# A change to a kernel

A Trainium2 kernel in Tile for eight cores. Each change is traced through the code before it is run; then its result is given, and at the end why.

## The inputs

From the reference program:

~~~python
D_MODEL = 1024
BATCH = 1
SEQ = 2048
DEPTH = 1
CHUNK = 64
N_META = 16
D_MIX = 2 * D_MODEL
SB_WIDTH = D_MIX // 2
SB_HEAD_DIM = 64
SB_HEADS = SB_WIDTH // SB_HEAD_DIM
SB_QBLOCK = 128
SSD_WIDTH = D_MIX - SB_WIDTH
SSD_HEAD_DIM = 64
SSD_HEADS = SSD_WIDTH // SSD_HEAD_DIM
SSD_GROUPS = 2
SSD_HEADS_PER_GROUP = SSD_HEADS // SSD_GROUPS
SSD_STATE = 128
SSD_CONV = 4
SSD_XBC = SSD_WIDTH + 2 * SSD_GROUPS * SSD_STATE
IN_WIDTHS = (SB_WIDTH, SB_WIDTH, SB_WIDTH, SB_WIDTH, SSD_WIDTH, SSD_XBC, SSD_HEADS)
D_IN = sum(IN_WIDTHS)
EPS = 1e-5
DT_MIN = 1e-3
DT_MAX = 1e-1
kernel_name = "hybrid_stickbreak_ssd_block"
_drawn_inputs = setup_float32
def setup_float32(seed: int = 0) -> dict:
    key = jax.random.key(0)
    ks = jax.random.split(key, 13)
    nrm = jax.random.normal
    x = nrm(ks[0], (BATCH, SEQ, D_MODEL), jnp.float32)
    meta_tokens = nrm(ks[1], (N_META, D_MODEL), jnp.float32)
    norm_w = 1.0 + 0.02 * nrm(ks[2], (DEPTH, D_MODEL), jnp.float32)
    w_in = nrm(ks[3], (DEPTH, D_MODEL, D_IN), jnp.float32) * D_MODEL ** -0.5
    conv_w = nrm(ks[4], (DEPTH, SSD_CONV, SSD_XBC), jnp.float32) * SSD_CONV ** -0.5
    conv_b = 0.02 * nrm(ks[5], (DEPTH, SSD_XBC), jnp.float32)
    dt0 = jnp.exp(jax.random.uniform(ks[6], (DEPTH, SSD_HEADS), jnp.float32,
                                     minval=math.log(DT_MIN), maxval=math.log(DT_MAX)))
    dt_bias = dt0 + jnp.log(-jnp.expm1(-dt0))
    a_log = jnp.log(jax.random.uniform(ks[7], (DEPTH, SSD_HEADS), jnp.float32, minval=1.0, maxval=16.0))
    d_skip = 1.0 + 0.1 * nrm(ks[8], (DEPTH, SSD_HEADS), jnp.float32)
    sb_norm_w = 1.0 + 0.02 * nrm(ks[9], (DEPTH, SB_WIDTH), jnp.float32)
    ssd_norm_w = 1.0 + 0.02 * nrm(ks[10], (DEPTH, SSD_WIDTH), jnp.float32)
    w_out = nrm(ks[11], (DEPTH, D_MIX, D_MODEL), jnp.float32) * D_MIX ** -0.5
    final_norm_w = 1.0 + 0.02 * nrm(ks[12], (D_MODEL,), jnp.float32)
    return {"x": x, "meta_tokens": meta_tokens, "norm_w": norm_w, "w_in": w_in,
            "conv_w": conv_w, "conv_b": conv_b, "dt_bias": dt_bias, "a_log": a_log,
            "d_skip": d_skip, "sb_norm_w": sb_norm_w, "ssd_norm_w": ssd_norm_w,
            "w_out": w_out, "final_norm_w": final_norm_w}
def setup_float32(seed=0):
    import zlib
    import numpy as np
    out = dict(_drawn_inputs(seed))
    spreads = {}
    factors = {'meta_tokens': 2.964,
     'conv_b': 3.799,
     'sb_norm_w': 5.717,
     'ssd_norm_w': 5.745,
     'final_norm_w': 2.892}
    for name, (base, spread) in spreads.items():
        noise = np.random.default_rng([zlib.crc32(name.encode()), seed]).standard_normal(out[name].shape)
        drawn = base * np.exp(spread * noise) if base else spread * noise
        out[name] = jnp.asarray(drawn.astype(out[name].dtype))
    for name, factor in factors.items():
        out[name] = (out[name] * factor).astype(out[name].dtype)
    return out
def setup_inputs():
    return {k: jnp.asarray(v).astype(jnp.bfloat16) for k, v in setup_float32(0).items()}
~~~

## The kernel

This version passes the check below.

~~~python
from concourse import bass, mybir
E = mybir.EngineType
F = mybir.ActivationFunctionType
A = mybir.AluOpType
BF = mybir.dt.bfloat16
F32 = mybir.dt.float32
GROUPS = [list(range(8))]
EPS = 1e-5
CLAMP = float(2 ** 31)
def input_shard_spec():
    return {}
def kernel(tc, ins, outs):
    nc = tc.nc
    out = outs[0]
    x, meta = ins["x"], ins["meta_tokens"]
    w_in, w_out = ins["w_in"], ins["w_out"]
    pid = nc.partition_id()
    def mm(o, l, r, start, stop=True):
        nc.tensor.matmul(o, l, r, start=start, stop=stop, skip_group_check=True)
    with (
        tc.sbuf_pool(name="cst", bufs=1) as cst,
        tc.sbuf_pool(name="xp", bufs=1) as xp,
        tc.sbuf_pool(name="wk", bufs=2) as wk,
        tc.psum_pool(name="pz", bufs=3) as pz,
        tc.psum_pool(name="pf", bufs=2) as pf,
        tc.psum_pool(name="px", bufs=2) as px,
        tc.psum_pool(name="po", bufs=1) as po,
    ):
        from contextlib import ExitStack
        region = ExitStack()
        region.enter_context(tc.manual_schedule(engines={E.PE, E.Activation, E.DVE, E.Pool, E.SP}))
        def zbank():
            return pz.tile([128, 512], F32, name="z", tag="z")
        def bank(dt=F32, n=512):
            return pf.tile([128, n], dt, name="f", tag="f")
        turn = [0]
        def anyb():
            turn[0] += 1
            return zbank() if turn[0] % 5 < 3 else bank()
        defer = []
        wup = px.tile([128, 512], F32, name="wup", tag="X")
        U0, W0, C0 = 0, 36864, 36864 + 32768
        D0 = C0 + 16384
        E0 = D0 + 14720
        grp = pid // 4
        wv_in = w_in[0, :, :].rearrange("(k p) c -> p k c", p=128)
        mt = cst.tile([16, 1024], BF, name="mt")
        xres = cst.tile([128, 2, 1024], BF, name="xres")
        xt = [xp.tile([128, 1024], BF, name=f"xt{i}", offset=W0 + 2048 * i) for i in range(8)]
        nwb = cst.tile([128, 8], BF, name="nwb")
        nc.scalar.dma_start(out=mt[:], in_=meta[:, :])
        nc.scalar.dma_start(out=nwb[:], in_=ins["norm_w"][0, :].rearrange("(k p) -> p k", p=128))
        def wload(t, o, off, w):
            nc.sync.dma_start(out=t[:, :, o:o + w], in_=wv_in[:, :, bass.ds(off, w)])
        wk_t = cst.tile([128, 8, 128], BF, name="wk_t")
        wq_t = cst.tile([128, 8, 128], BF, name="wq_t")
        wv_t = cst.tile([128, 8, 128], BF, name="wv_t")
        wx_t = xp.tile([128, 8, 384], BF, name="wx_t", offset=E0)
        wg_t = xp.tile([128, 8, 258], BF, name="wg_t", offset=E0 + 6144)
        nc.sync.dma_start(out=xres[:, 1, :], in_=x[0, bass.ds(pid * 128 + 1024, 128), :])
        def xload(i):
            nc.sync.dma_start(out=xt[i][:], in_=x[0, 128 * i:128 * i + 128, :])
        for i in range(4):
            xload(i)
        wload(wk_t, 0, 1024 + pid * 128, 128)
        xload(4)
        xload(5)
        wload(wq_t, 0, pid * 128, 128)
        xload(6)
        xload(7)
        wload(wv_t, 0, 2048 + pid * 128, 128)
        wload(wx_t, 0, 5120 + pid * 128, 128)
        wload(wg_t, 0, 3072 + pid * 128, 128)
        wload(wg_t, 128, 4096 + pid * 128, 128)
        wload(wg_t, 256, 6656 + pid * 2, 2)
        cwb = cst.tile([128, 3, 4], BF, name="cwb")
        cbb = cst.tile([128, 3], BF, name="cbb")
        for i, off in enumerate([pid * 128, 1024 + grp * 128, 1280 + grp * 128]):
            nc.sync.dma_start(out=cwb[:, i, :], in_=ins["conv_w"][0, :, bass.ds(off, 128)].rearrange("a p -> p a"))
            nc.sync.dma_start(out=cbb[:, i:i + 1], in_=ins["conv_b"][0, bass.ds(off, 128)].unsqueeze(1))
        wload(wx_t, 128, 6144 + grp * 128, 128)
        wload(wx_t, 256, 6400 + grp * 128, 128)
        hv = cst.tile([128, 3, 2], BF, name="hv")
        for i, nm in enumerate(["dt_bias", "a_log", "d_skip"]):
            nc.sync.dma_start(out=hv[:, i, :], in_=ins[nm][0, bass.ds(pid * 2, 2)].partition_broadcast(128))
        nc.sync.dma_start(out=xres[:, 0, :], in_=x[0, bass.ds(pid * 128, 128), :])
        def const(name, val, sel=None, dt=BF, fill=0.0, n=128):
            t = cst.tile([128, n], dt, name=name)
            nc.gpsimd.memset(t[:], val)
            if sel is not None:
                op, base, cm, step = sel
                nc.gpsimd.affine_select(out=t[:], in_=t[:], compare_op=op, fill=fill, base=base,
                                        pattern=[[step, n]], channel_multiplier=cm)
            return t
        ident = const("ident", 1.0, (A.is_equal, 0, 1, -1))
        uT = xp.tile([128, 8, 2304], BF, name="uT", offset=U0)
        nc.gpsimd.memset(uT[:, :, 2064:2304], 0.0)
        zero = cst.tile([128, 512], BF, name="zero")
        nc.vector.memset(zero[:], 0.0)
        trA = const("trA", 1.0, (A.is_ge, 0, 1, -1))
        ntrA = const("ntrA", -1.0, (A.is_ge, 0, 1, -1))
        coA = const("coA", 1.0, (A.is_gt, 0, -1, 1))
        trS = const("trS", 1.0, (A.is_ge, 0, -1, 1))
        ones = const("ones", 1.0)
        negm = const("negm", 0.0, (A.is_ge, 0, -1, 1), fill=-1e30)
        kT = cst.tile([128, 2304], BF, name="kT")
        nc.gpsimd.memset(kT[:, 2064:2304], 0.0)
        qT = cst.tile([128, 2048], BF, name="qT")
        V = cst.tile([128, 9, 2, 128], BF, name="V")
        xr = xp.tile([128, 2067], BF, name="xr", offset=D0)
        nc.gpsimd.memset(xr[:, 0:3], 0.0)
        br = xp.tile([128, 2, 516], BF, name="br", offset=D0 + 4160)
        b0r = cst.tile([128, 19], BF, name="b0r")
        nc.gpsimd.memset(b0r[:, 0:3], 0.0)
        gz = cst.tile([128, 16, 256], BF, name="gz")
        dtr = cst.tile([128, 17, 2], F32, name="dtr")
        nc.gpsimd.memset(dtr[:], 0.0)
        wm = [cst.tile([128, 2, 128], BF, name=f"wm{h}") for h in range(2)]
        for h in range(2):
            nc.gpsimd.memset(wm[h][:], 0.0)
        cw = cst.tile([128, 3, 4], F32, name="cw")
        cb = cst.tile([128, 3], F32, name="cb")
        hvf = cst.tile([128, 3, 2], F32, name="hvf")
        cdg = cst.tile([128, 3, 4, 128], BF, name="cdg")
        sX = cst.tile([128, 2064], BF, name="sX")
        sB0 = cst.tile([128, 16], BF, name="sB0")
        sBo = cst.tile([128, 2, 512], BF, name="sBo")
        sBC = cst.tile([128, 4, 2, 512], BF, name="sBC")
        epst = cst.tile([128, 1], F32, name="epst")
        nc.vector.memset(epst[:], EPS)
        anchor = []
        def act(*a, **k):
            i_ = nc.scalar.activation(*a, **k)
            for p_ in anchor:
                tc.add_manual_dep(i_.ins, p_.ins.name,
                                  mybir.DependencyInfo(mybir.DependencyClass.NoSync, mybir.DependencyReason.DATA),
                                  reason="act tables")
            return i_
        def new_phase(table):
            return nc.scalar.preload_act_table_set(table)
        LE, SI = "natural_log_exp_and_others", "silu_and_others"
        new_phase(LE)
        def rstd_of(ssq, n, name, parts=128):
            l = wk.tile([128, n], F32, name=name + "l", tag="rsl%d" % n)
            r = wk.tile([128, n], F32, name=name + "r", tag="rsr%d" % n)
            act(l[:parts], ssq[:parts], F.Ln, scale=1.0 / 1024, bias=epst[:parts, 0:1])
            act(r[:parts], l[:parts], F.Exp, scale=-0.5)
            return r
        def sumsq(dst, src, eng, parts=128):
            if eng == 0:
                j = xp.tile([128, 1024], BF, name="junkA", offset=D0 + 10560)
                act(j[:parts], src, F.Square, accum_out=dst)
            else:
                j = xp.tile([128, 1024], BF, name="junkV", offset=D0 + 8448)
                nc.vector.scalar_tensor_tensor(j[:parts], src, 1.0, src, op0=A.mult, op1=A.mult, accum_out=dst)
        def scale_w(t, o, n):
            nc.gpsimd.tensor_tensor(t[:, :, o:o + n], t[:, :, o:o + n], nwb[:].unsqueeze(2).to_broadcast([128, 8, n]), op=A.mult)
        def copy(dst, src, eng):
            if eng == 0:
                act(dst, src, F.Copy)
            else:
                nc.vector.tensor_copy(dst, src)
        def collective(dst, src, **kw):
            with tc.collective(replica_groups=GROUPS, shared_outs=[dst], sems=1) as cc:
                (recv,) = cc.sems
                cc.remote_dma_broadcast_einops(dst, src, remote_sem=recv, **kw)
                cc.wait_inc(recv, 16, acquire=[dst])
        uo = xp.tile([128, 8, 128], BF, name="uo", offset=C0)
        srcs = {"own": (xres[:, 1, :], 128), "meta": (mt[:], 16)}
        for i in range(8):
            srcs[i] = (xt[i][:], 128)
        def norm_group(names):
            sq = wk.tile([128, 2], F32, name="sqg", bufs=3)
            for n_, nm in enumerate(names):
                src, parts = srcs[nm]
                if parts < 128:
                    nc.vector.memset(sq[:, n_:n_ + 1], 1.0)
                sumsq(sq[:parts, n_:n_ + 1], src, n_, parts)
            return sq
        def diags(names, r):
            out_ = []
            for n_, nm in enumerate(names):
                parts = srcs[nm][1]
                dg = wk.tile([128, 128], BF, name="dg", bufs=4)
                nc.vector.tensor_scalar(dg[:parts, :parts], ident[:parts, :parts], r[:parts, n_:n_ + 1], None, op0=A.mult)
                out_.append(dg)
            return out_
        def transp_group(names, dgs):
            ev = []
            for n_, nm in enumerate(names):
                src, parts = srcs[nm]
                dg = dgs[n_]
                for hf in range(2):
                    p = anyb()
                    for k in range(4):
                        kk = 4 * hf + k
                        mm(p[:, 128 * k:128 * k + parts], src[:, 128 * kk:128 * kk + 128], dg[:parts, :parts], True)
                    pv = p[:].rearrange("p (k t) -> p k t", k=4)[:, :, 0:parts]
                    if nm == "own":
                        dst = uo[:, 4 * hf:4 * hf + 4, :]
                    else:
                        t0 = 0 if nm == "meta" else 16 + 128 * nm
                        dst = uT[:, 4 * hf:4 * hf + 4, t0:t0 + parts]
                    ev.append((dst, pv, hf))
            return ev
        def later_(f):
            if defer_on[0]:
                defer.append(f)
            else:
                f()
        defer_on = [False]
        def getb():
            return bank() if defer_on[0] else anyb()
        def projT(dst, w, t0, n, eng):
            p = getb()
            for k in range(8):
                mm(p[:, :n], w[:, k, :], uT[:, k, t0:t0 + n], k == 0, k == 7)
            later_(lambda: copy(dst, p[:, :n], eng))
        def proj_v(j0, nj, eng):
            p = getb()
            for j in range(nj):
                for e in range(2):
                    o = 256 * j + 128 * e
                    b = 256 * (j0 + j) + e
                    for k in range(8):
                        mm(p[:, o:o + 128], uT[:, k, b:b + 255:2], wv_t[:, k, :], k == 0, k == 7)
            later_(lambda: copy(V[:, j0:j0 + nj, :, :], p[:, :256 * nj].rearrange("p (j e c) -> p j e c", j=nj, e=2), eng))
        def proj_k(c, eng):
            projT(kT[:, 16 + 512 * c:528 + 512 * c], wk_t, 16 + 512 * c, 512, eng)
        def proj_q(c, eng):
            projT(qT[:, 512 * c:512 * c + 512], wq_t, 16 + 512 * c, 512, eng)
        def proj_x(c, eng):
            t0 = 16 + 512 * c
            projT(xr[:, 3 + t0:515 + t0], wx_t[:, :, 0:128], t0, 512, eng)
        def conv(dst, src, i, t0, n):
            p = getb()
            for j in range(4):
                mm(p[:, :n], cdg[:, i, j, :], src[:, t0 + j:t0 + j + n], j == 0, j == 3)
            act(dst, p[:, :n], F.Silu, bias=cb[:, i:i + 1])
        def proj_g(i):
            p = getb()
            for k in range(8):
                mm(p[:, :258], uT[:, k, 16 + 128 * i:144 + 128 * i], wg_t[:, k, :], k == 0, k == 7)
            act(gz[:, i, :], p[:, :256], F.Silu)
            nc.vector.tensor_copy(dtr[:, i + 1, :], p[:, 256:258])
        G = [["own", "meta"], [0, 1], [2, 3], [4, 5], [6, 7]]
        for _ in range(16):
            mm(wup[:], zero[:, :128], zero[:], True)
        dgs = diags(G[0], rstd_of(norm_group(G[0]), 2, "rg"))
        for g_ in range(5):
            sn = norm_group(G[g_ + 1]) if g_ < 4 else None
            ev = transp_group(G[g_], dgs)
            if g_ < 4:
                dgs = diags(G[g_ + 1], rstd_of(sn, 2, "rg"))
            for e_ in ev:
                copy(*e_)
            if g_ == 0:
                collective(uT[:, :, 1040:2064], uo[:], repeat="R p k t -> S p k (R t)")
                scale_w(wk_t, 0, 128)
                scale_w(wq_t, 0, 128)
                scale_w(wv_t, 0, 128)
                scale_w(wx_t, 0, 128)
            if g_ == 2:
                projT(kT[:, 0:16], wk_t, 0, 16, 1)
                proj_k(0, 1)
            if g_ == 3:
                proj_q(0, 0)
                proj_v(0, 2, 1)
        nc.gpsimd.tensor_copy(cw[:], cwb[:])
        nc.gpsimd.tensor_copy(cb[:], cbb[:])
        nc.gpsimd.tensor_copy(hvf[:], hv[:])
        for i in range(3):
            for j in range(4):
                nc.gpsimd.tensor_scalar(cdg[:, i, j, :], ident[:], cw[:, i, j:j + 1], None, op0=A.mult)
        new_phase(SI)
        proj_k(1, 1)
        proj_q(1, 0)
        proj_v(2, 2, 1)
        projT(xr[:, 3:19], wx_t[:, :, 0:128], 0, 16, 1)
        proj_x(0, 0)
        scale_w(wg_t, 0, 258)
        proj_x(1, 1)
        scale_w(wx_t, 128, 256)
        p = bank()
        for k in range(8):
            mm(p[:16, :2], uT[:, k, 0:16], wg_t[:, k, 256:258], k == 0, k == 7)
        nc.vector.tensor_copy(dtr[:16, 0, :], p[:16, :2])
        proj_g(0)
        proj_g(1)
        conv(sX[:, 0:16], xr, 0, 0, 16)
        for c in range(2):
            conv(sX[:, 16 + 512 * c:528 + 512 * c], xr, 0, 16 + 512 * c, 512)
        for i in range(2, 8):
            proj_g(i)
        new_phase(LE)
        wo = xp.tile([128, 16, 1024], BF, name="wo", offset=W0)
        nc.sync.dma_start(out=wo[:], in_=w_out[0, :, :].rearrange("(k p) c -> p k c", p=128))
        snw_b = cst.tile([128, 16], BF, name="snw_b")
        snw = cst.tile([128, 16], F32, name="snw")
        nc.sync.dma_start(out=snw_b[:, 0:8], in_=ins["sb_norm_w"][0, :].rearrange("(k p) -> p k", p=128))
        nc.sync.dma_start(out=snw_b[:, 8:16], in_=ins["ssd_norm_w"][0, :].rearrange("(k p) -> p k", p=128))
        fw = cst.tile([128, 1024], BF, name="fw")
        nc.sync.dma_start(out=fw[:], in_=ins["final_norm_w"][:].partition_broadcast(128))
        ysend = [xp.tile([128, 8, 256], BF, name=f"ysend{i}", offset=E0 + 4096 * i) for i in range(2)]
        ubc = xp.tile([128, 8, 515], BF, name="ubc", offset=D0 + 6272)
        units = [(c, j, h) for c in range(4) for j in range(2 * c + 1, -1, -1) for h in range(2)]
        NU = len(units)
        ust = [dict() for _ in units]
        chunk = [dict(X=[None, None], O=None) for _ in range(4)]
        def st_a(u):
            c, j, h = units[u]
            hp = slice(64 * h, 64 * h + 64)
            last = j == 2 * c + 1
            e3 = wk.tile([128, 3, 528], BF, name="e3", bufs=6)
            ust[u]["e3"] = e3
            q0 = 512 * c
            for e in range(2):
                z = zbank()
                b = 256 * j + e
                if last:
                    mm(z[:, 0:272], kT[hp, b:b + 255:2], qT[hp, q0 + 240:q0 + 512], True)
                    b = 256 * j + 256 + e
                    mm(z[:, 272:288], kT[hp, b:b + 255:2], qT[hp, q0 + 496:q0 + 512], True)
                    act(e3[:, 1 - e, 240:528], z[:, 0:288], F.Exp, scale=0.125)
                else:
                    mm(z[:], kT[hp, b:b + 255:2], qT[hp, q0:q0 + 512], True)
                    act(e3[:, 1 - e, 0:512], z[:], F.Exp, scale=0.125)
        def st_sel(u):
            c, j, h = units[u]
            e3 = ust[u]["e3"]
            def sel(c0, c1, base):
                nc.gpsimd.affine_select(out=e3[:, 0:2, c0:c1], in_=e3[:, 0:2, c0:c1], compare_op=A.is_gt,
                                        fill=0.0, base=base - 1, pattern=[[1, 2], [1, c1 - c0]],
                                        channel_multiplier=-2)
            if j == 2 * c + 1:
                nc.gpsimd.memset(e3[:, 1:3, 128:240], 0.0)
                sel(240, 496, 0)
                sel(512, 528, 0)
            elif j == 2 * c:
                sel(0, 240, 16)
        def rng(u):
            c, j, h = units[u]
            return (240, 528) if j == 2 * c + 1 else (0, 512)
        def st_b(u):
            e3 = ust[u]["e3"]
            lo, hi = rng(u)
            nc.vector.tensor_scalar(e3[:, 0:2, lo:hi], e3[:, 0:2, lo:hi], CLAMP, None, op0=A.min)
            nc.vector.scalar_tensor_tensor(e3[:, 2, lo:hi], e3[:, 1, lo:hi], 1.0, e3[:, 0, lo:hi],
                                           op0=A.add, op1=A.mult)
            lg = wk.tile([128, 528], BF, name="lg", bufs=5)
            ust[u]["lg"] = lg
            nc.gpsimd.tensor_tensor(lg[:, lo:hi], e3[:, 1, lo:hi], e3[:, 2, lo:hi], op=A.add)
        def st_ln(u):
            lo, hi = rng(u)
            lg = ust[u]["lg"]
            act(lg[:, lo:hi], lg[:, lo:hi], F.Ln, bias=1.0)
        def st_tr(u):
            c, j, h = units[u]
            lg = ust[u]["lg"]
            if j == 2 * c + 1:
                X = px.tile([128, 512], F32, name="X", tag="X")
                chunk[c]["X"][h] = X
                mm(X[:], zero[:, :128], zero[:], True)
                mm(X[:, 240:512], trA[:], lg[:, 240:512], False)
                mm(X[:, 0:16], trA[:], lg[:, 512:528], False)
                mm(X[:, 496:512], ones[:], lg[:, 512:528], False)
            else:
                X = chunk[c]["X"][h]
                mm(X[:], trA[:], lg[:, 0:512], False)
        def st_q(u):
            c, j, h = units[u]
            X = chunk[c]["X"][h]
            Q = wk.tile([128, 528], BF, name="Q", bufs=3)
            ust[u]["Q"] = Q
            if j == 2 * c + 1:
                act(Q[:, 240:512], X[:, 240:512], F.Exp, scale=-1.0)
                act(Q[:, 512:528], X[:, 0:16], F.Exp, scale=-1.0)
            else:
                act(Q[:, 0:512], X[:], F.Exp, scale=-1.0)
        def st_co(u):
            c, j, h = units[u]
            X, lg = chunk[c]["X"][h], ust[u]["lg"]
            if j == 2 * c + 1:
                mm(X[:, 0:16], ntrA[:], lg[:, 512:528], False)
                mm(X[:, 240:512], coA[:], lg[:, 240:512], False)
            elif j > 0:
                mm(X[:], coA[:], lg[:, 0:512], False)
        def st_w(u):
            c, j, h = units[u]
            e3, Q = ust[u]["e3"], ust[u]["Q"]
            lo = rng(u)[0]
            nc.vector.tensor_tensor(e3[:, 1:3, lo:512], e3[:, 1:3, lo:512],
                                    Q[:, lo:512].unsqueeze(1).to_broadcast([128, 2, 512 - lo]), op=A.mult)
            if lo:
                nc.vector.tensor_tensor(wm[h][:, :, 112:128], e3[:, 1:3, 512:528],
                                        Q[:, 512:528].unsqueeze(1).to_broadcast([128, 2, 16]), op=A.mult)
        def st_av(u):
            c, j, h = units[u]
            e3 = ust[u]["e3"]
            last = j == 2 * c + 1
            if last and h == 0:
                O = po.tile([128, 512], F32, name="O", tag="O")
                chunk[c]["O"] = O
                mm(O[:], zero[:, :128], zero[:], True)
            O = chunk[c]["O"]
            o = 256 * h
            for e in range(2):
                if last:
                    mm(O[:, o + 192:o + 256], wm[h][:, e, :], V[:, j + 1, e, 64 * h:64 * h + 64], False)
                for i in range(1 if last else 0, 4):
                    mm(O[:, o + 64 * i:o + 64 * i + 64], e3[:, 1 + e, 128 * i:128 * i + 128],
                       V[:, j, e, 64 * h:64 * h + 64], False)
            if j == 0:
                s0 = 4 * (c % 2)
                nc.vector.tensor_tensor(ysend[c // 2][:, s0:s0 + 4, 64 * h:64 * h + 64],
                                        O[:, o:o + 256].rearrange("p (i d) -> p i d", d=64),
                                        gz[:, 4 * c:4 * c + 4, 64 * h:64 * h + 64], op=A.mult)
        def tick(T, fill):
            def ok(i):
                return 0 <= i < NU
            if ok(T - 5):
                st_co(T - 5)
            if ok(T - 3):
                st_tr(T - 3)
            if ok(T - 4):
                st_q(T - 4)
            if ok(T):
                st_a(T)
            if ok(T - 5):
                st_w(T - 5)
            if ok(T - 1):
                st_b(T - 1)
            if ok(T):
                st_sel(T)
            if ok(T - 2):
                st_ln(T - 2)
            now = list(defer)
            defer.clear()
            for f in now:
                f()
            for f in fill:
                f()
            if ok(T - 5):
                st_av(T - 5)
        def flush():
            for f in defer:
                f()
            defer.clear()
        ddg = cst.tile([128, 128], BF, name="ddg")
        dcol = cst.tile([128, 1], F32, name="dcol")
        nc.gpsimd.tensor_copy(dcol[0:64], hvf[0:64, 2, 0:1])
        nc.gpsimd.tensor_copy(dcol[64:128], hvf[64:128, 2, 1:2])
        nc.gpsimd.tensor_scalar(ddg[:], ident[:], dcol[:, 0:1], None, op0=A.mult)
        def sm(name, dt=F32):
            return cst.tile([128, 17, 2], dt, name=name)
        def hb(i):
            return hvf[:, i, :].unsqueeze(1).to_broadcast([128, 17, 2])
        ssd = {}
        def ssd_prelim():
            av = cst.tile([128, 2], F32, name="av")
            act(av[:], hvf[:, 1, :], F.Exp)
            nc.vector.tensor_scalar(av[:], av[:], -1.0, None, op0=A.mult)
            dv, dn, dt_ = sm("dv"), sm("dn"), sm("dt_")
            nc.vector.tensor_tensor(dv[:], dtr[:], hb(0), op=A.add)
            nc.vector.scalar_tensor_tensor(dn[:], dv[:], -1.0, dv[:], op0=A.mult, op1=A.min)
            act(dn[:], dn[:], F.Exp)
            act(dn[:], dn[:], F.Ln, bias=1.0)
            nc.vector.scalar_tensor_tensor(dt_[:], dv[:], 0.0, dn[:], op0=A.max, op1=A.add)
            nc.gpsimd.affine_select(out=dt_[:, 0, :], in_=dt_[:, 0, :], compare_op=A.is_gt, fill=0.0, base=16,
                                    pattern=[[0, 2]], channel_multiplier=-1)
            dA, ndA = sm("dA", BF), sm("ndA", BF)
            nc.vector.tensor_tensor(dA[:], dt_[:], av[:].unsqueeze(1).to_broadcast([128, 17, 2]), op=A.mult)
            nc.vector.tensor_scalar(ndA[:], dA[:], -1.0, None, op0=A.mult)
            yield
            p = bank()
            mm(p[:, 0:34], trS[:], dA[:].rearrange("p a b -> p (a b)"), True)
            mm(p[:, 64:98], ones[:], dA[:].rearrange("p a b -> p (a b)"), True)
            yield
            ac, eA, dE, cD = sm("ac"), sm("eA"), sm("dE"), sm("cD")
            nc.vector.tensor_copy(ac[:].rearrange("p a b -> p (a b)"), p[:, 0:34])
            nc.vector.tensor_tensor(dE[:].rearrange("p a b -> p (a b)"), p[:, 64:98], ac[:].rearrange("p a b -> p (a b)"), op=A.subtract)
            act(dE[:], dE[:], F.Exp)
            act(cD[:].rearrange("p a b -> p (a b)"), p[:, 64:98], F.Exp)
            act(eA[:], ac[:], F.Exp)
            ssd.update(dt_=dt_, dA=dA, ndA=ndA, eA=eA, dE=dE, cD=cD)
        hst = cst.tile([128, 128], F32, name="hst")
        def bc64(t, n0, n, parts=128):
            return t[:parts, n0:n0 + n, :].unsqueeze(3).to_broadcast([parts, n, 2, 64])
        def r4(ap, n):
            return ap.rearrange("p (n h d) -> p n h d", n=n, h=2)
        def ssd_meta():
            dt_, dE = ssd["dt_"], ssd["dE"]
            p = bank(BF, 1024)
            nc.tensor.transpose(p[:16, 0:128], sX[:, 0:16], ident[:])
            nc.tensor.transpose(p[:16, 256:384], sB0[:], ident[:])
            xd0 = wk.tile([16, 128], BF, name="xd0")
            b0 = wk.tile([16, 128], BF, name="b0")
            nc.vector.tensor_tensor(r4(xd0[:], 1), r4(p[:16, 0:128], 1), bc64(dt_, 0, 1, 16), op=A.mult)
            nc.vector.tensor_tensor(r4(xd0[:], 1), r4(xd0[:], 1), bc64(dE, 0, 1, 16), op=A.mult)
            nc.vector.tensor_copy(b0[:], p[:16, 256:384])
            p = bank()
            mm(p[:, 0:128], b0[:], xd0[:], True)
            nc.vector.tensor_copy(hst[:], p[:, 0:128])
            hcur = wk.tile([128, 128], BF, name="hb", bufs=3)
            ssd["h"] = hcur
            nc.vector.tensor_copy(hcur[:], hst[:])
        def Bt(n, i=0):
            c, o = (n - 1) // 4, 128 * ((n - 1) % 4)
            return sBC[:, c, i, o:o + 128]
        def ssd_pair(n):
            dt_, dA, ndA, eA, dE, cD = (ssd[k] for k in ("dt_", "dA", "ndA", "eA", "dE", "cD"))
            t0 = 16 + 128 * (n - 1)
            p = bank(BF, 1024)
            for a in range(2):
                ta = t0 + 128 * a
                nc.tensor.transpose(p[:, 128 * a:128 * a + 128], sX[:, ta:ta + 128], ident[:])
                nc.tensor.transpose(p[:, 256 + 128 * a:384 + 128 * a], Bt(n + a), ident[:])
            yield
            xd = wk.tile([128, 256], BF, name="xd")
            xe = wk.tile([128, 256], BF, name="xe")
            bn = wk.tile([128, 256], BF, name="bn")
            nc.vector.tensor_tensor(r4(xd[:], 2), r4(p[:, 0:256], 2), bc64(dt_, n, 2), op=A.mult)
            act(bn[:], p[:, 256:512], F.Copy)
            nc.gpsimd.tensor_tensor(r4(xe[:], 2), r4(xd[:], 2), bc64(dE, n, 2), op=A.mult)
            sg = bank()
            mm(sg[:], ident[:], negm[:].unsqueeze(1).to_broadcast([128, 4, 128]), True)
            mm(sg[:], trS[:], ndA[:, n:n + 2, :].rearrange("p a b -> p (a b)").unsqueeze(2).to_broadcast([128, 4, 128]), False)
            for a in range(2):
                for h in range(2):
                    o = 256 * a + 128 * h
                    mm(sg[:, o:o + 128], dA[:, n + a, h:h + 1].to_broadcast([128, 128]), trS[:], False)
            yield
            L = wk.tile([128, 512], BF, name="L")
            act(L[:], sg[:], F.Exp)
            cbp = bank()
            for a in range(2):
                mm(cbp[:, 128 * a:128 * a + 128], Bt(n + a), Bt(n + a, 1), True)
            for a in range(2):
                mm(cbp[:, 256 + 128 * a:384 + 128 * a], bn[:, 128 * a:128 * a + 128], xe[:, 128 * a:128 * a + 128], True)
            yield
            def hstep(a):
                for h in range(2):
                    nc.vector.scalar_tensor_tensor(hst[:, 64 * h:64 * h + 64], hst[:, 64 * h:64 * h + 64],
                                                   cD[:, n + a, h:h + 1],
                                                   cbp[:, 256 + 128 * a + 64 * h:320 + 128 * a + 64 * h], op0=A.mult, op1=A.add)
                hcur = wk.tile([128, 128], BF, name="hb", bufs=3)
                nc.vector.tensor_copy(hcur[:], hst[:])
                return hcur
            h0 = ssd["h"]
            h1 = hstep(0)
            M = wk.tile([128, 512], BF, name="M")
            nc.vector.tensor_tensor(M[:].rearrange("p (a h t) -> p a h t", a=2, h=2),
                                    L[:].rearrange("p (a h t) -> p a h t", a=2, h=2),
                                    cbp[:, 0:256].rearrange("p (a t) -> p a t", a=2).unsqueeze(2).to_broadcast([128, 2, 2, 128]),
                                    op=A.mult)
            ssd["h"] = hstep(1)
            y = bank()
            mm(y[:], zero[:, :128], zero[:], True)
            for a in range(2):
                ta = t0 + 128 * a
                mm(y[:, 128 * a:128 * a + 128], sX[:, ta:ta + 128], ddg[:], False)
            mm(y[:, 256:384], Bt(n, 1), h0[:], False)
            yield
            mm(y[:, 384:512], Bt(n + 1, 1), h1[:], False)
            for a in range(2):
                for h in range(2):
                    o = 128 * a + 64 * h
                    mm(y[:, o:o + 64], M[:, 256 * a + 128 * h:256 * a + 128 * h + 128], xd[:, o:o + 64], False)
            yield
            y1 = wk.tile([128, 256], F32, name="y1", bufs=1)
            nc.vector.tensor_tensor(r4(y1[:], 2), r4(y[:, 256:512], 2), bc64(eA, n, 2), op=A.mult)
            y2 = wk.tile([128, 256], BF, name="y2")
            nc.vector.tensor_tensor(y2[:], y1[:], y[:, 0:256], op=A.add)
            i = n - 1
            nc.gpsimd.tensor_tensor(ysend[i // 8][:, i % 8:i % 8 + 2, 128:256], y2[:].rearrange("p (a d) -> p a d", a=2),
                                    gz[:, i:i + 2, 128:256], op=A.mult)
        yrec = [xp.tile([128, 8, 256], BF, name=f"yrec{i}", offset=C0 + 4096 * i) for i in range(2)]
        fin = [xp.tile([128, 1024], BF, name=f"fin{i}", offset=C0 + 8192 + 2048 * i) for i in range(2)]
        gat = [xp.tile([128, 8, 1024], BF, name=f"gat{i}", offset=U0 + 16384 * i) for i in range(2)]
        def exchange(dst, src, **kw):
            with tc.collective(replica_groups=GROUPS, shared_outs=[dst[:]], sems=1) as cc:
                (recv,) = cc.sems
                inc = cc.remote_dma_broadcast_einops(dst[:], src[:], remote_sem=recv, **kw)
                cc.wait_inc(recv, 16, acquire=[dst[:]])
        def final(hf):
            exchange(yrec[hf], ysend[hf], rearrange="R p S c -> S p R c")
            yield
            yr = yrec[hf]
            sq = wk.tile([128, 2], F32, name="sqf")
            j0 = xp.tile([128, 8, 128], BF, name="junkA", offset=D0 + 10560)
            act(j0[:], yr[:, :, 0:128], F.Square, accum_out=sq[:, 0:1])
            j1 = xp.tile([128, 8, 128], BF, name="junkV", offset=D0 + 8448)
            nc.vector.scalar_tensor_tensor(j1[:], yr[:, :, 128:256], 1.0, yr[:, :, 128:256], op0=A.mult, op1=A.mult,
                                           accum_out=sq[:, 1:2])
            r = rstd_of(sq, 2, "rf")
            yT = xp.tile([128, 2, 8, 128], BF, name="yT", offset=D0)
            yield
            for s in range(2):
                yn = xp.tile([128, 8, 128], BF, name="yn", offset=D0 + 12672)
                nc.vector.tensor_scalar(yn[:], yr[:, :, 128 * s:128 * s + 128], r[:, s:s + 1], None, op0=A.mult)
                p = bank(BF, 1024)
                for R in range(8):
                    nc.tensor.transpose(p[:, 128 * R:128 * R + 128], yn[:, R, :], ident[:])
                copy(yT[:, s, :, :], p[:].rearrange("p (a b) -> p a b", a=8), s)
                yield
            hr = xp.tile([128, 1024], F32, name="hr", offset=D0 + 4096)
            for n in range(2):
                p = bank()
                for k in range(16):
                    mm(p[:], yT[:, k // 8, k % 8, :], wo[:, k, 512 * n:512 * n + 512], k == 0, k == 15)
                    if k == 7:
                        yield
                nc.vector.tensor_tensor(hr[:, 512 * n:512 * n + 512], p[:], xres[:, hf, 512 * n:512 * n + 512], op=A.add)
                yield
            sq = wk.tile([128, 1], F32, name="sqh")
            sumsq(sq[:, 0:1], hr[:], 0)
            r = rstd_of(sq, 1, "rh")
            nc.vector.scalar_tensor_tensor(fin[hf][:], hr[:], r[:, 0:1], fw[:], op0=A.mult, op1=A.mult)
            yield
            exchange(gat[hf], fin[hf], repeat="R p f -> S p R f")
            nc.sync.dma_start(out=out[0, 1024 * hf:1024 * hf + 1024, :].rearrange("(r p) d -> p r d", p=128), in_=gat[hf][:])
        def bc_load():
            nc.sync.dma_start(out=ubc[:], in_=uT[:, :, bass.ds((pid % 4) * 512 + 13, 515)])
            projT(b0r[:, 3:19], wx_t[:, :, 128:256], 0, 16, 1)
        def bc_proj(i, t0, n):
            p = bank()
            for k in range(8):
                mm(p[:, :n], wx_t[:, k, 128 + 128 * i:256 + 128 * i], ubc[:, k, t0:t0 + n], k == 0, k == 7)
            later_(lambda: copy(br[:, i, t0:t0 + n], p[:, :n], 1))
        early = [
            lambda: proj_k(2, 1), lambda: proj_v(4, 2, 1), lambda: (proj_q(2, 0), bc_load()),
            lambda: proj_x(2, 1), lambda: proj_x(3, 1),
            lambda: (bc_proj(0, 0, 258), bc_proj(0, 258, 257)), lambda: (bc_proj(1, 0, 258), bc_proj(1, 258, 257)),
            lambda: proj_k(3, 1), lambda: proj_v(6, 2, 1), lambda: proj_q(3, 1), lambda: proj_v(8, 1, 1),
        ]
        def wo_scale(k):
            nc.vector.tensor_scalar(wo[:, k, :], wo[:, k, :], snw[:, k:k + 1], None, op0=A.mult)
        defer_on[0] = True
        for T in range(12):
            fl = [early.pop(0)] if early else []
            if T == 3:
                fl.append(lambda: nc.vector.tensor_copy(snw[:], snw_b[:]))
            if T >= 4:
                fl.append(lambda k=2 * T - 8: (wo_scale(k), wo_scale(k + 1)))
            tick(T, fl)
        flush()
        defer_on[0] = False
        new_phase(SI)
        brec = xp.tile([128, 8, 2, 512], BF, name="brec", offset=C0)
        for i in range(2):
            conv(sBo[:, i, :], br[:, i, :], 1 + i, 0, 512)
        collective(brec[:], sBo[:], repeat="R p i t -> S p R i t")
        nc.sync.dma_start(out=sBC[:], in_=brec[:, bass.ds(grp * 4, 4), :, :])
        conv(sB0[:], b0r, 1, 0, 16)
        for c in range(2, 4):
            conv(sX[:, 16 + 512 * c:528 + 512 * c], xr, 0, 16 + 512 * c, 512)
        for i in range(8, 16):
            proj_g(i)
        anchor.append(new_phase(LE))
        region.close()
        def later():
            yield from ssd_prelim()
            yield
            ssd_meta()
            yield
            for n in (1, 3, 5, 7):
                yield from ssd_pair(n)
            yield
            fin0 = final(0)
            next(fin0)
            yield
            yield
            for n in (9, 11, 13, 15):
                for _ in ssd_pair(n):
                    yield
                    if next(fin0, 1) is None:
                        yield
            for _ in fin0:
                yield
        gen = later()
        T = 12
        while T < NU + 6:
            k = 2 if T < NU else 1
            tick(T, [lambda: next(gen, None)] * k)
            T += 1
        for _ in gen:
            pass
        for _ in final(1):
            pass
~~~

## The check

Each version is built for the chip and then run in the instruction-level simulator with its race detector on. The run must end, and the outputs must be finite and agree with the reference within bounds. A version can fail by a data race, a semaphore race, a deadlock, NaN or inf, wrong values, a read of memory that it has not written, or a refusal by the build. The simulator fills memory that was never written with NaN and refuses most reads of bytes that still belong to an earlier tile. Tile gives a tile its slot at its first write; tiles of one tag take their slots in the order in which the code first writes them, while other ready work may be reordered; a deadlock over slots is found when the kernel is built. The race detector takes semaphore waits and drains, with what follows from them, as order. Queue order serves between TensorE's matmuls and transposes, except in the row-tile case below; on another engine it does not order a compute instruction's write after an earlier compute instruction's read, whatever the distance. It also counts as data races, when nothing orders them, two engines on one PSUM bank and 32-partition quadrant, reads included; two matmuls from different row tiles of one tiling mode into one bank and quadrant; and two Pool instructions in which different Q7 cores both read or both write the same 16 partitions, the cores being counted from each operand's start partition. A wait on an engine's compute instruction covers its earlier compute instructions. Most reads of SBUF or PSUM bytes last written under another tensor's name are refused, padding included.

## Change 1, to the kernel above

~~~diff
--- before.py
+++ after.py
@@ -44,8 +44,9 @@
         E0 = D0 + 14720
         grp = pid // 4
         wv_in = w_in[0, :, :].rearrange("(k p) c -> p k c", p=128)
-        mt = cst.tile([16, 1024], BF, name="mt")
+        mt = xp.tile([16, 1024], BF, name="mt", offset=W0 + 18432)
         xres = cst.tile([128, 2, 1024], BF, name="xres")
+        xown = xp.tile([128, 1024], BF, name="xown", offset=W0 + 16384)
         xt = [xp.tile([128, 1024], BF, name=f"xt{i}", offset=W0 + 2048 * i) for i in range(8)]
         nwb = cst.tile([128, 8], BF, name="nwb")
         nc.scalar.dma_start(out=mt[:], in_=meta[:, :])
@@ -57,7 +58,7 @@
         wv_t = cst.tile([128, 8, 128], BF, name="wv_t")
         wx_t = xp.tile([128, 8, 384], BF, name="wx_t", offset=E0)
         wg_t = xp.tile([128, 8, 258], BF, name="wg_t", offset=E0 + 6144)
-        nc.sync.dma_start(out=xres[:, 1, :], in_=x[0, bass.ds(pid * 128 + 1024, 128), :])
+        nc.sync.dma_start(out=xown[:], in_=x[0, bass.ds(pid * 128 + 1024, 128), :])
         def xload(i):
             nc.sync.dma_start(out=xt[i][:], in_=x[0, 128 * i:128 * i + 128, :])
         for i in range(4):
@@ -84,6 +85,8 @@
         for i, nm in enumerate(["dt_bias", "a_log", "d_skip"]):
             nc.sync.dma_start(out=hv[:, i, :], in_=ins[nm][0, bass.ds(pid * 2, 2)].partition_broadcast(128))
         nc.sync.dma_start(out=xres[:, 0, :], in_=x[0, bass.ds(pid * 128, 128), :])
+        for i in range(2):
+            nc.sync.dma_start(out=xres[64 * i:64 * i + 64, 1, :], in_=x[0, bass.ds(pid * 64 + 1024 + 512 * i, 64), :])
         def const(name, val, sel=None, dt=BF, fill=0.0, n=128):
             t = cst.tile([128, n], dt, name=name)
             nc.gpsimd.memset(t[:], val)
@@ -124,7 +127,7 @@
         cdg = cst.tile([128, 3, 4, 128], BF, name="cdg")
         sX = cst.tile([128, 2064], BF, name="sX")
         sB0 = cst.tile([128, 16], BF, name="sB0")
-        sBo = cst.tile([128, 2, 512], BF, name="sBo")
+        sBo = xp.tile([128, 2, 512], BF, name="sBo", offset=E0 + 4096)
         sBC = cst.tile([128, 4, 2, 512], BF, name="sBC")
         epst = cst.tile([128, 1], F32, name="epst")
         nc.vector.memset(epst[:], EPS)
@@ -166,7 +169,7 @@
                 cc.remote_dma_broadcast_einops(dst, src, remote_sem=recv, **kw)
                 cc.wait_inc(recv, 16, acquire=[dst])
         uo = xp.tile([128, 8, 128], BF, name="uo", offset=C0)
-        srcs = {"own": (xres[:, 1, :], 128), "meta": (mt[:], 16)}
+        srcs = {"own": (xown[:], 128), "meta": (mt[:], 16)}
         for i in range(8):
             srcs[i] = (xt[i][:], 128)
         def norm_group(names):
@@ -301,7 +304,9 @@
         nc.sync.dma_start(out=snw_b[:, 8:16], in_=ins["ssd_norm_w"][0, :].rearrange("(k p) -> p k", p=128))
         fw = cst.tile([128, 1024], BF, name="fw")
         nc.sync.dma_start(out=fw[:], in_=ins["final_norm_w"][:].partition_broadcast(128))
-        ysend = [xp.tile([128, 8, 256], BF, name=f"ysend{i}", offset=E0 + 4096 * i) for i in range(2)]
+        ysA = xp.tile([128, 8, 2, 128], BF, name="ysA", offset=E0)
+        ysD = xp.tile([128, 8, 2, 64], BF, name="ysD", offset=E0 + 4096)
+        ysBC = [xp.tile([128, 8, 64], BF, name=f"ysBC{i}", offset=E0 + 6144 + 1024 * i) for i in range(2)]
         ubc = xp.tile([128, 8, 515], BF, name="ubc", offset=D0 + 6272)
         units = [(c, j, h) for c in range(4) for j in range(2 * c + 1, -1, -1) for h in range(2)]
         NU = len(units)
@@ -411,10 +416,21 @@
                     mm(O[:, o + 64 * i:o + 64 * i + 64], e3[:, 1 + e, 128 * i:128 * i + 128],
                        V[:, j, e, 64 * h:64 * h + 64], False)
             if j == 0:
-                s0 = 4 * (c % 2)
-                nc.vector.tensor_tensor(ysend[c // 2][:, s0:s0 + 4, 64 * h:64 * h + 64],
+                if h == 0:
+                    chunk[c]["yb"] = wk.tile([128, 4, 128], BF, name="yb")
+                yb = chunk[c]["yb"]
+                nc.vector.tensor_tensor(yb[:, :, 64 * h:64 * h + 64],
                                         O[:, o:o + 256].rearrange("p (i d) -> p i d", d=64),
                                         gz[:, 4 * c:4 * c + 4, 64 * h:64 * h + 64], op=A.mult)
+        def st_out(c):
+            yb = chunk[c]["yb"]
+            p = bank(BF, 1024)
+            for i in range(4):
+                nc.tensor.transpose(p[:, 128 * i:128 * i + 128], yb[:, i, :], ident[:])
+            if c < 2:
+                nc.vector.tensor_copy(ysA[:, 4 * c:4 * c + 4, 0, :], p[:, 0:512].rearrange("p (i t) -> p i t", i=4))
+            else:
+                nc.vector.tensor_copy(ysBC[c - 2][:].rearrange("p s t -> p (s t)"), p[:, 0:512])
         def tick(T, fill):
             def ok(i):
                 return 0 <= i < NU
@@ -442,6 +458,8 @@
                 f()
             if ok(T - 5):
                 st_av(T - 5)
+            if ok(T - 6) and units[T - 6][1:] == (0, 1) and units[T - 6][0] < 3:
+                st_out(units[T - 6][0])
         def flush():
             for f in defer:
                 f()
@@ -572,53 +590,99 @@
             y2 = wk.tile([128, 256], BF, name="y2")
             nc.vector.tensor_tensor(y2[:], y1[:], y[:, 0:256], op=A.add)
             i = n - 1
-            nc.gpsimd.tensor_tensor(ysend[i // 8][:, i % 8:i % 8 + 2, 128:256], y2[:].rearrange("p (a d) -> p a d", a=2),
-                                    gz[:, i:i + 2, 128:256], op=A.mult)
-        yrec = [xp.tile([128, 8, 256], BF, name=f"yrec{i}", offset=C0 + 4096 * i) for i in range(2)]
-        fin = [xp.tile([128, 1024], BF, name=f"fin{i}", offset=C0 + 8192 + 2048 * i) for i in range(2)]
-        gat = [xp.tile([128, 8, 1024], BF, name=f"gat{i}", offset=U0 + 16384 * i) for i in range(2)]
-        def exchange(dst, src, **kw):
-            with tc.collective(replica_groups=GROUPS, shared_outs=[dst[:]], sems=1) as cc:
-                (recv,) = cc.sems
-                inc = cc.remote_dma_broadcast_einops(dst[:], src[:], remote_sem=recv, **kw)
-                cc.wait_inc(recv, 16, acquire=[dst[:]])
-        def final(hf):
-            exchange(yrec[hf], ysend[hf], rearrange="R p S c -> S p R c")
-            yield
-            yr = yrec[hf]
-            sq = wk.tile([128, 2], F32, name="sqf")
-            j0 = xp.tile([128, 8, 128], BF, name="junkA", offset=D0 + 10560)
-            act(j0[:], yr[:, :, 0:128], F.Square, accum_out=sq[:, 0:1])
-            j1 = xp.tile([128, 8, 128], BF, name="junkV", offset=D0 + 8448)
-            nc.vector.scalar_tensor_tensor(j1[:], yr[:, :, 128:256], 1.0, yr[:, :, 128:256], op0=A.mult, op1=A.mult,
-                                           accum_out=sq[:, 1:2])
-            r = rstd_of(sq, 2, "rf")
-            yT = xp.tile([128, 2, 8, 128], BF, name="yT", offset=D0)
-            yield
-            for s in range(2):
-                yn = xp.tile([128, 8, 128], BF, name="yn", offset=D0 + 12672)
-                nc.vector.tensor_scalar(yn[:], yr[:, :, 128 * s:128 * s + 128], r[:, s:s + 1], None, op0=A.mult)
-                p = bank(BF, 1024)
+            yg = wk.tile([128, 2, 128], BF, name="yg")
+            nc.gpsimd.tensor_tensor(yg[:], y2[:].rearrange("p (a d) -> p a d", a=2), gz[:, i:i + 2, 128:256], op=A.mult)
+            yield
+            p = bank(BF, 1024)
+            for a in range(2):
+                nc.tensor.transpose(p[:, 128 * a:128 * a + 128], yg[:, a, :], ident[:])
+            if i < 8:
+                act(ysA[:, i:i + 2, 1, :], p[:, 0:256].rearrange("p (i t) -> p i t", i=2), F.Copy)
+            else:
+                s0, m = 2 * (i % 4), (i - 8) // 4
+                act(ysD[:, s0:s0 + 4, m, :], p[:, 0:256].rearrange("p (i t) -> p i t", i=4), F.Copy)
+        yrA = xp.tile([128, 8, 2, 128], BF, name="yrA", offset=C0)
+        yrD = xp.tile([128, 8, 2, 64], BF, name="yrD", offset=C0 + 4096)
+        yrBC = xp.tile([128, 8, 2, 64], BF, name="yrBC", offset=C0 + 6144)
+        finA = xp.tile([128, 1024], BF, name="finA", offset=C0 + 8192)
+        finBC = xp.tile([128, 1024], BF, name="finBC", offset=C0 + 10240)
+        gatA = xp.tile([128, 8, 1024], BF, name="gatA", offset=U0)
+        gatBC = xp.tile([128, 8, 1024], BF, name="gatBC", offset=U0 + 16384)
+        hrA = xp.tile([128, 1024], F32, name="hrA", offset=D0)
+        hrBC = xp.tile([128, 1024], F32, name="hrBC", offset=D0 + 4096)
+        sqA = xp.tile([128, 8, 2, 128], BF, name="sqA", offset=D0 + 8192)
+        sqBC = xp.tile([128, 8, 2, 64], BF, name="sqBC", offset=D0 + 8192)
+        sqD = xp.tile([128, 8, 2, 64], BF, name="sqD", offset=D0 + 12288)
+        def proj_out(lhs, M, k0, n):
+            p = bank()
+            for R in range(8):
+                mm(p[:M, :], lhs(R), wo[:, k0 + R, 512 * n:512 * n + 512], R == 0, R == 7)
+            return p
+        def rms_of(sqs, M):
+            q = bank()
+            for m, f in enumerate(sqs):
                 for R in range(8):
-                    nc.tensor.transpose(p[:, 128 * R:128 * R + 128], yn[:, R, :], ident[:])
-                copy(yT[:, s, :, :], p[:].rearrange("p (a b) -> p a b", a=8), s)
+                    mm(q[:M, m:m + 1], f(R), ones[:, 0:1], R == 0, R == 7)
+            n = len(sqs)
+            r = wk.tile([128, 2], F32, name="rfin")
+            act(r[:M, 0:n], q[:M, 0:n], F.Ln, scale=1.0 / 1024, bias=epst[:M, 0:1])
+            act(r[:M, 0:n], r[:M, 0:n], F.Exp, scale=-0.5)
+            return r
+        def finish(hr, fin, gat, P, row0, nrow):
+            s2 = wk.tile([128, 2], F32, name="s2")
+            act(fin[P, 0:512], hr[P, 0:512], F.Square, accum_out=s2[P, 0:1])
+            nc.vector.scalar_tensor_tensor(fin[P, 512:1024], hr[P, 512:1024], 1.0, hr[P, 512:1024], op0=A.mult, op1=A.mult,
+                                           accum_out=s2[P, 1:2])
+            r = wk.tile([128, 1], F32, name="rh")
+            nc.vector.tensor_tensor(r[P, :], s2[P, 0:1], s2[P, 1:2], op=A.add)
+            act(r[P, :], r[P, :], F.Ln, scale=1.0 / 1024, bias=epst[P, 0:1])
+            act(r[P, :], r[P, :], F.Exp, scale=-0.5)
+            nc.vector.scalar_tensor_tensor(fin[P, :], hr[P, :], r[P, 0:1], fw[P, :], op0=A.mult, op1=A.mult)
+            yield
+            collective(gat[P, :, :], fin[P, :], repeat="R p f -> S p R f")
+            nc.sync.dma_start(out=out[0, row0:row0 + 8 * nrow, :].rearrange("(r p) d -> p r d", p=nrow), in_=gat[P, :, :])
+        def final_a():
+            collective(yrA[:], ysA[:], rearrange="R p S m t -> S p R m t")
+            yield
+            act(sqA[:, :, 0, :], yrA[:, :, 0, :], F.Square)
+            nc.gpsimd.tensor_tensor(sqA[:, :, 1, :], yrA[:, :, 1, :], yrA[:, :, 1, :], op=A.mult)
+            yield
+            r = rms_of([lambda R: sqA[:, R, 0, :], lambda R: sqA[:, R, 1, :]], 128)
+            for m in (1, 0):
+                for n in range(2):
+                    p = proj_out(lambda R: yrA[:, R, m, :], 128, 8 * m, n)
+                    o = slice(512 * n, 512 * n + 512)
+                    nc.vector.scalar_tensor_tensor(hrA[:, o], p[:], r[:, m:m + 1], xres[:, 0, o] if m else hrA[:, o],
+                                                   op0=A.mult, op1=A.add)
+                    yield
+            yield from finish(hrA, finA, gatA, slice(0, 128), 0, 128)
+        def final_d():
+            collective(yrD[:], ysD[:], rearrange="R p S m t -> S p R m t")
+            yield
+            act(sqD[:], yrD[:], F.Square)
+            yield
+            r = rms_of([lambda R: sqD[:, R, :, :].rearrange("p m t -> p (m t)")], 128)
+            for n in range(2):
+                p = proj_out(lambda R: yrD[:, R, :, :].rearrange("p m t -> p (m t)"), 128, 8, n)
+                o = slice(512 * n, 512 * n + 512)
+                nc.vector.scalar_tensor_tensor(hrBC[:, o], p[:], r[:, 0:1], xres[:, 1, o], op0=A.mult, op1=A.add)
                 yield
-            hr = xp.tile([128, 1024], F32, name="hr", offset=D0 + 4096)
+        def final_bc(i):
+            collective(yrBC[:, :, i, :], ysBC[i][:], rearrange="R p S t -> S p R t")
+            yield
+            M, P = 64 + 64 * i, slice(64 * i, 64 * i + 64)
+            nc.vector.tensor_tensor(sqBC[:, :, i, :], yrBC[:, :, i, :], yrBC[:, :, i, :], op=A.mult)
+            def lhs(t):
+                return lambda R: t[:, R, 0:i + 1, :].rearrange("p m t -> p (m t)")
+            ps_ = []
             for n in range(2):
-                p = bank()
-                for k in range(16):
-                    mm(p[:], yT[:, k // 8, k % 8, :], wo[:, k, 512 * n:512 * n + 512], k == 0, k == 15)
-                    if k == 7:
-                        yield
-                nc.vector.tensor_tensor(hr[:, 512 * n:512 * n + 512], p[:], xres[:, hf, 512 * n:512 * n + 512], op=A.add)
+                ps_.append(proj_out(lhs(yrBC), M, 0, n))
+                if n == 0:
+                    r = rms_of([lhs(sqBC)], M)
+                o = slice(512 * n, 512 * n + 512)
+                nc.vector.scalar_tensor_tensor(hrBC[P, o], ps_[n][P, :], r[P, 0:1], hrBC[P, o], op0=A.mult, op1=A.add)
                 yield
-            sq = wk.tile([128, 1], F32, name="sqh")
-            sumsq(sq[:, 0:1], hr[:], 0)
-            r = rstd_of(sq, 1, "rh")
-            nc.vector.scalar_tensor_tensor(fin[hf][:], hr[:], r[:, 0:1], fw[:], op0=A.mult, op1=A.mult)
-            yield
-            exchange(gat[hf], fin[hf], repeat="R p f -> S p R f")
-            nc.sync.dma_start(out=out[0, 1024 * hf:1024 * hf + 1024, :].rearrange("(r p) d -> p r d", p=128), in_=gat[hf][:])
+            yield from finish(hrBC, finBC, gatBC, P, 1024 + 512 * i, 64)
         def bc_load():
             nc.sync.dma_start(out=ubc[:], in_=uT[:, :, bass.ds((pid % 4) * 512 + 13, 515)])
             projT(b0r[:, 3:19], wx_t[:, :, 128:256], 0, 16, 1)
@@ -666,24 +730,31 @@
             for n in (1, 3, 5, 7):
                 yield from ssd_pair(n)
             yield
-            fin0 = final(0)
-            next(fin0)
+            fa = final_a()
+            next(fa)
             yield
             yield
             for n in (9, 11, 13, 15):
                 for _ in ssd_pair(n):
                     yield
-                    if next(fin0, 1) is None:
+                    if next(fa, 1) is None:
                         yield
-            for _ in fin0:
+            for _ in fa:
                 yield
+            yield from final_d()
         gen = later()
         T = 12
         while T < NU + 6:
-            k = 2 if T < NU else 1
-            tick(T, [lambda: next(gen, None)] * k)
+            tick(T, [lambda: next(gen, None)] * 2)
             T += 1
-        for _ in gen:
+            if T - 6 == 24:
+                fb = final_bc(0)
+            if T - 6 >= 24:
+                for _ in gen:
+                    pass
+                next(fb, None)
+        for _ in fb:
             pass
-        for _ in final(1):
+        st_out(3)
+        for _ in final_bc(1):
             pass
~~~

### Trace

1. Hunks in order.
 - `mt` moves to xp at W0+18432; new `xown` at W0+16384; the own-row load goes to `xown`.
 - `xres[:, 1, :]` is loaded as two 64-row halves.
 - `sBo` moves to E0+4096; `srcs["own"]` reads `xown`.
 - `ysend` becomes `ysA` (E0, 4096 B), `ysD` (E0+4096, 2048 B), `ysBC[i]` (E0+6144+1024i).
 - `st_av` writes `yb` (wk, bufs 2); `st_out` transposes it through a `pf` bank; `tick` calls it at T-6.
 - `ssd_pair` gains `yg`, a yield, a transpose and an ACT copy.
 - The final phase is rewritten: `yrA/yrD/yrBC`, `finA/finBC`, `gatA/gatBC`, `hrA/hrBC`, `sq*`, `proj_out`, `rms_of`, `finish`, three generators.
 - The driver loop changes.

2. Offsets. W0=36864, C0=69632, D0=86016, E0=100736. `xt` fills W0..W0+16384, `xown` W0+16384..18432, `mt` 18432..20480. `wo` takes 32768 B from W0, so it covers all of them, and its load comes after the group 0 transposes that read `xown` and `mt`. Tile orders overlapping tiles under fixed offsets as it already did for `xt` under `wo`. `mt` is only written on 16 partitions and read as `mt[:]`, 16 partitions. This closes.

3. `sBo` at E0+4096..6144 lies inside `wx_t` (E0..E0+6144), and `ysA` is E0..4096, `ysD` E0+4096..6144. `wg_t` is E0+6144..10272; `ysBC` ends at E0+8192. Who still reads `wx_t` when `sBo` is written? `conv(sBo...)` runs after `bc_proj`, `projT(b0r...)` and the `proj_x(3)`, all in ticks 0 to 11. And `wg_t`: `proj_g(8..15)` run before `region.close()`.
 Could `ysA` be written before that? Chunk 0 has 4 units (j=1,0 by h), so units 0..3; chunk 1 units 4..11; chunk 2 12..23; chunk 3 24..39; NU=40. `st_out(0)` comes at T-6=3, T=9, inside the first 12 ticks. `ysA` (E0..E0+4096) is then first written at T=9, while `wx_t` is live until its last reader.
 Early list by tick: 0 proj_k, 1 proj_v, 2 proj_q+bc_load, 3 proj_x(2), 4 proj_x(3), 5 bc_proj(0), 6 bc_proj(1), 7 proj_k(3), 8 proj_v, 9 proj_q, 10 proj_v(8). The last `wx_t` reader is tick 6. `conv(sX, ...)` and `conv(sB0)` read `xr`, `b0r` and `cdg`, not `wx_t`. In the original, the same region was written by `ysend[0]` at unit 2, T=7. Closes.

4. Does `sBo` keep its bytes until its broadcast reads them, before `ysD` is written? `ysD` is written by pair n=9 onward, after the collective. The release of `sBo` waits on the collective. Closes by Tile's tracked dependency.

5. `ysA` written while `sBo` sits at E0+4096: ranges [0,4096) and [4096,6144), disjoint. Does any read of `ysBC`, `ysD` go under another name? `ysA[:]` is read whole by `final_a`. Slots written: m=0 by `st_out(0)` (0..3) and `st_out(1)` (4..7); m=1 by pairs n=1,3,5,7 with i=0,2,4,6. `st_out(1)`: last unit 11, T=17. `final_a` starts after four pairs. `later()` steps: prelim has 2 yields, plus one, meta, one, then each pair has yields: original 5, now 6. At 2 steps per tick from T=12: 3 + 1 + 24 + 1 = 29 yields before `next(fa)`, hence about T=26. That follows T=17. Closes.

6. `brec` at C0 is 8·2·512·2=16384 B, ending at D0; `yrA` C0..4096 overlaps it. `sBC` is loaded from `brec` earlier. `yrD` C0+4096, `yrBC` C0+6144..8192, `finA`, `finBC` up to C0+12288. Remote writes into `yrA` on a peer are ordered by the collective's `shared_outs`, as for `yrec` before at the same C0.

7. D0 overlays: `hrA` D0..4096, `hrBC` 4096..8192, `sqA` 8192..12288, `sqBC` 8192..10240, `sqD` 12288..14336. E0=D0+14720, fits. Former users: `xr` (D0..4134), `br`, `ubc` (6272..14512), junk. `xr` is last read by `conv` before region close. `hrBC` lives across `final_d` to `final_bc`, and no other final-phase tile intersects 4096..8192. `sqA` gives way to `sqBC` after `final_a`. `hrA` as 128×1024 F32 is 4096 B: D0..D0+4096.

8. `ssd_pair` for i≥8: `s0, m = 2 * (i % 4), (i - 8) // 4`. i=8: s0=0, m=0, slots 0..3; i=10: s0=4; i=12: s0=0, m=1; i=14: s0=4. Each writes `ysD[:, s0:s0+4, m, :]`, 64 tokens per slot: 128 columns per tile become two slots. Block i of 128 tokens from 1024: row 1024+64·S+512·m, S=2·(i%4)+half. Core S owns rows 64S+1024 and +512, matching `xres[64i:64i+64,1]`. The free-dim layout `p (i t)` with i=4, t=64 is right.
 `st_out(2)`: chunk 2, tokens 1024..1535, `ysBC[0]` as (s t), 8×64: slot S holds 64S. Right.

9. Layout: yb is [token, 4, channels 128]; transposed gives [channel, token]. `yrA[:, R, m, :]` has channel on partitions, R the source core, as lhsT against `wo[:, k0+R]`, rows 128·(k0+R).. of w_out. Norm: rms over channels by `ones` matmul of squares. r scales per token after the projection, and `snw` is in `wo`. Right. Transpose output is BF into a `bank(BF,1024)`, dtype matches `yb`. `yg` BF likewise.

10. `rms_of`: column m=0 is a start=True group of 8 on `q[:, 0:1]`, then column 1 with its own start. `first_mm` clears bits of the bank, but group 0 is complete by then and data is kept, per the Trainium skill's PSUM page. Closes. In `final_bc(1)`, M=128 uses `lhs` over m 0..1 of `yrBC` and `sqBC`, both filled by then, since i=0 preceded; output partitions 64..127 are the ones used. For i=0, `yrBC[:, R, 0:1, :]` gives 64 columns.

11. `finish` writes `fin[P,0:512]` as junk, then the result; the sum `s2` and `r` are on P. `gat[P,:,:]` from `fin[P,:]`, for P = 64..127 likewise. `rms_of` for i=1 writes `r[:128]`. Quadrants match: SBUF inputs `hrBC[P]`, `r[P]`, `fw[P]` all start at 0 or 64. `collective(gat[P,...])` acquires the slice. `gatA` U0..16384 and `gatBC` over `uT`, whose last reader is `proj_g`; `gatBC` ends U0+32768 ≤ W0. The [P] out DMA goes `(r p)` with p=64: row 1024+512i+64r+p. Matches.

12. PSUM: `pf` has 2 slots. Does any holder keep a bank across more allocations? In `final_bc`, `ps_[0]` is allocated, then `rms_of` allocates q; then ps_[0] is read, then ps_[1] allocated. Two live, fits. In `final_a`, no bank crosses a yield, r is SBUF. In `ssd_pair`, `p` (transpose), `sg`, `cbp`, `y` cross yields while ticks may add `st_out` and `final_a` banks. Program order per tile: `sg` is written, yield, read first thing next step, then `cbp` is allocated. Between, `fa` steps may write `rms_of` q and a `proj_out` p, two banks: first-write order sg, q, p. p takes sg's slot and waits for sg's reader `act(L)`, which is coded later. Is there a cyclic dependency? PE executes in program order after `region.close()` only as scheduled; but if Tile schedules outside a manual region, the reader on ACT is ready work depending on sg alone, so it runs. The PE queue: `p` waits for L's read on ACT; ACT's L read waits on sg only. Later-coded ACT may be reordered ahead of the earlier-coded `act(r)`, which waits on q, already placed. So no cycle.

13. Test cases where the blocked writer precedes a needed one: `y` is half written (matmuls before the yield, the rest after), then read. Between: `fa` step may write two banks, q and p; or `st_out` one. Slots: y in slot A, q in B, p would need A, freed only by y's readers, whose matmuls into y are coded after p on PE. PE can be reordered here, since the remaining `y` matmuls are not first writes and do not depend on `p`. `fa`'s q is in step `next(fa)` 3, with one p: the next fa call follows a pair yield. Does that step fall at y's split? Calls: `next(fa)` once, then one per pair yield, n=9 yields 1..6. fa resume 1 does squares, resume 2 q and p, after pair yield 2 (sg open, case 12), resumes 3..5 one p each. With y open at yield 4, resume 4 uses one p: fits two slots, plus `st_out(2)` at T=29: its bank after the tick's fills. A third would wait on y, resolved by reorder as above.

14. Driver: T-6==24 at T=30, `fb` created, the generator drained, then `next(fb)` once per tick. T=29 ran `st_out(2)` (unit 23, T-6=23), before `fb`. T ends at 46; `st_out(3)` follows `st_av(39)` at T=44. `yb` bufs 2: chunk 3 takes chunk 1's slot. Closes. Draining `gen` at T=30 issues many banks, each consumed in line.

15. Space: cst loses `mt`, `sBo` (4 KiB); wk gains `yb` 2 KiB, `yg` 1 KiB, small ones. Removed `rsl1`, `sqf`. xp is unchanged. No growth.

16. Nothing found fails. The riskiest access is the third `pf` bank beside the open `y`, closed by the later `y` matmuls not being first writes. The forecast is a pass, with slot order the doubt.

Verdict before the run: it passes the check (chance of passing: 69 in 100).

### Result

The version passed the check.

## Why change 1 passed

A near version deadlocked:

~~~text
concourse.bass_interp.DeadlockException: Deadlock detected!
Tile X_1538 (needed by I-1539, InstMatmult from kernel.py::19) is waiting for a slot of tag 'X' (without tag= or offset=, a tile's tag is its name) of pool 'px' (bufs=2); all of that tag's slots are held by X_1033, X_1077.
Tile O_1674 (needed by I-1675, InstMatmult from kernel.py::19) is waiting for a slot of tag 'O' (without tag= or offset=, a tile's tag is its name) of pool 'po' (bufs=1); all of that tag's slots are held by O_1175.
[cut]
~~~

From that version to this one:

~~~diff
--- before.py
+++ after.py
@@ -128,5 +128,5 @@
         sX = cst.tile([128, 2064], BF, name="sX")
         sB0 = cst.tile([128, 16], BF, name="sB0")
-        sBo = xp.tile([128, 2, 512], BF, name="sBo", offset=E0)
+        sBo = xp.tile([128, 2, 512], BF, name="sBo", offset=E0 + 4096)
         sBC = cst.tile([128, 4, 2, 512], BF, name="sBC")
         epst = cst.tile([128, 1], F32, name="epst")
~~~

The change could most easily have broken at `sBo`, a 2048-byte tile in the fixed-offset area. `offset=E0 + 4096` puts it at E0+4096..E0+6144, beside `ysA` (E0..E0+4096) and under `ysD`. Code order decides this. `st_out(0)` first writes `ysA` at T=9, inside the first twelve ticks. `conv(sBo[:, i, :], ...)` follows those ticks, and `ysD` is first written by pair 9, after `sBo` has been broadcast.

The near version put `sBo` at E0, inside `ysA`. `sBo` then needs `ysA` released. Its last reader is the collective in `final_a`, which follows pairs 1 to 7. Those pairs fill `ysA[:, i:i + 2, 1, :]` and read `sBC`, loaded from `brec`, which is filled from `sBo`. That is a cycle.

The message is cut, and the lines shown name downstream waiters only: tags 'X' and 'O', with X_1033, X_1077 and O_1175 holding slots, likely chunk 1's tiles, whose remaining work follows the blocked `sBo` write. The rule comes from the code, the message and the check's slot statement: a tile whose first write comes later in the code cannot take bytes of an earlier tile that is released only through the later one.

On a chip. No chip run of this version is shown, and a pass in the simulator leaves that open.

The trace in hindsight. The forecast was right. Step 5, "ranges [0,4096) and [4096,6144), disjoint", with step 4's order of `sBo` before `ysD`, closes the place that broke in the near version, but as an overlap of bytes; the slot cycle was never traced.

Step 13 is false in "plus `st_out(2)` at T=29" beside the open `y`. At the end of tick 29 pair 9 stands at its third yield with `cbp` open; `y` and resume 4 come in the drain after that tick.

Step 16 is false for the same reason: no third `pf` bank stands beside the open `y`, because resumes 4 and 5 write one bank each and read it before the next. Steps 12 and 13 are also wrong that `p` must take the slot of `sg` or `y`. The only reader of `q` in `rms_of`, the `F.Ln` activation, is coded before the first write of `p`, so the slot of `q` can be freed first and these cases need no reordering.

To carry over. When a tile moves to a fixed offset over others, order the first writes in the code and check that no earlier overlapping tile is released only by work that depends on the moved one.
